# Two transformer layers: attention, gated MLP, routed experts, streamed weights

A Trainium2 kernel in raw Bass, and a series of changes to it. Each change is traced through the code, then its result is given.

The kernel streams weight units from HBM into `raw`, and ACT and DVE split each unit into a high part `whi` and a low part `wlo`, so that PE forms a precise product from three matmuls. Semaphores order the engines: `hi_ready`, `lo_ready` and `used` hand a unit from engine to engine, and `s_phase` separates the phases. In the MLP each block of 256 columns passes through 22 chunks; a chunk has two up products into banks 4 to 6, a `Silu` on ACT, a product on DVE, and a down product that PE issues one chunk later, or at the end of an `ffn_pe` call for its last chunk. While a block runs, the norm of the next block is spread over the `between` slots of its chunks: ACT squares, PE sums into `bank(7)`, ACT and DVE form the reciprocal root, and the scaled result waits in `xs`.

## The inputs

The reference program's inputs, by name, type and shape:

~~~text
x: float32 [1, 512, 1024]
c: float32 [1, 1024]
ctx: float32 [1, 256, 1024]
c_ctx: float32 [1024]
w_mod: float32 [2, 1024, 6144]
b_mod: float32 [2, 6144]
norm_g: float32 [2, 2, 1024]
a_w_in: float32 [1, 1024, 672]
a_g_cq: float32 [1, 256]
a_g_ckv: float32 [1, 128]
a_w_uq: float32 [1, 256, 1152]
a_w_ukv: float32 [1, 128, 1536]
a_g_q: float32 [1, 96]
a_g_k: float32 [1, 96]
a_w_out: float32 [1, 1024, 1024]
f_w_gate: float32 [1, 1024, 2816]
f_w_up: float32 [1, 1024, 2816]
f_w_down: float32 [1, 2816, 1024]
c_w_in: float32 [1, 1024, 3072]
c_g_q: float32 [1, 64]
c_g_k: float32 [1, 64]
c_rpb: float32 [1, 16, 15, 31]
c_w_out: float32 [1, 1024, 1024]
m_w_router: float32 [1, 1024, 8]
m_w_gate: float32 [1, 8, 1024, 1408]
m_w_up: float32 [1, 8, 1024, 1408]
m_w_down: float32 [1, 8, 1408, 1024]
~~~

## The kernel

This version passes the check below. Parts that the changes do not touch are left out, as marked.

~~~python
from contextlib import ExitStack
import numpy as np
import concourse.bass as bass
from concourse import mybir
F32 = mybir.dt.float32
F32R = mybir.dt.float32r
I32 = mybir.dt.int32
ALU = mybir.AluOpType
ACT = mybir.ActivationFunctionType
AX = mybir.AxisListType.X
ds = bass.ds
P = 128
D = 1024
KC = D // P
SEQ, CTX = 512, 256
T = SEQ + CTX
GRID_W, ROWS = 64, 8
EPS = 1e-6
A_HEADS, A_NOPE, A_ROPE, A_QK = 12, 64, 32, 96
A_QR, A_KVR = 256, 128
PAIRS0, PAIRS1 = A_HEADS // 2, 8
DH = 64
WIN_R, WIN_C = 8, 16
FF_CHUNKS = 22
EXPERTS, EX_CHUNKS = 8, 11
U = 1024
BIG = 1e30
BLK = 256
ITEMS = (2 * SEQ + EXPERTS * (BLK - 1)) // BLK
COLS = ITEMS + 1
BIAS_TILES = 7
LOCAL = [([0, 1], 0), ([0, 1, 2], 2), ([1, 2, 3], 2), ([2, 3], 5)]
TR_MOD0, N_MOD = 0, 16
TR_AIN = TR_MOD0 + N_MOD
TR_PAIR0 = TR_AIN + 2
TR_OUT0 = TR_PAIR0 + PAIRS0
TR_MLP = TR_OUT0 + 3
# ... lines 38 to 40 left out
TR_EXP = TR_OUT1 + 3
TR_END = TR_EXP + EXPERTS * EX_CHUNKS
LO0, USED0 = 4, 1
NPT = [2, 2]
class At:
    def __init__(self, units, fills):
        self.u, self.f = units, fills
# ... lines 48 to 60 left out
AT = plan()
NORM_AT = {"n0": 0, "n1": 1, "n2": 4, "n3": 5}
def build(nc, io, stop_after=None):
    ctx = ExitStack()
    with ctx:
        _build(nc, io, ctx, stop_after)
def _build(nc, io, ctx, stop_after):
    def sem(name):
        return ctx.enter_context(nc.semaphore(name))
    at = [(nc.sbuf_base + 63) // 64 * 64]
    def place(name, shape, dt, offset=None):
        size = int(np.prod(shape[1:])) * 4
        off = at[0] if offset is None else offset
        t = nc.alloc_sbuf_tensor_at(name, shape, dt, offset=off)
        if offset is None:
            at[0] += (size + 31) // 32 * 32
        return t
    class Area:
        def __init__(self, start):
            self.at = start
        def __call__(self, name, shape, dt=F32):
            t = place(name, shape, dt, self.at)
            self.at += (int(np.prod(shape[1:])) * 4 + 31) // 32 * 32
            return t
        def pair(self, name, shape):
            return self(name + "_hi", shape, F32R), self(name + "_lo", shape, F32R)
# ... lines 87 to 108 left out
    PS = ctx.enter_context(nc.psum_tensor("ps", [P, 8, 512], F32))
    def slot(s, a=0, b=1024):
        return PS[:, 2 * s:2 * s + 2, :].rearrange("p a b -> p (a b)")[:, a:b]
    def bank(b, a, n):
        return PS[:, b, a:a + n]
# ... lines 114 to 260 left out
    block = ctx.enter_context(nc.Block())
    def mm3(pe, out, w, x, first, last, skip=False):
        for n, (a, b) in enumerate(((0, 0), (0, 1), (1, 0))):
            ins = pe.matmul(out, w[a], x[b], start=first and n == 0, stop=last and n == 2,
                            skip_group_check=skip)
        return ins
    def pieces(n):
        return [(0, n)] if n <= 512 else [(0, 512), (512, n)]
    PHASES = {n: k for k, n in enumerate((
        "mods0", "norm0", "ain", "lat", "four", "att0", "split0", "out0", "mlp", "mods1", "norm1",
        "att1", "split1", "out1", "router", "moe"))}
    def phase_end(eng, name):
        eng.drain().then_inc(s_phase, 1)
        eng.wait_ge(s_phase, 4 * (PHASES[name] + 1))
    def three(row):
        return row.rearrange("p (r u) -> p r u", r=3)
    def all_of(t):
        return t[tuple(slice(None) for _ in t.shape)]
    CONSTS = (("ident", ident), ("ones", ones), ("cond", cond), ("bmod", bmod), ("ng", ng), ("gcol", gcol),
              ("ones96", ones96), ("ones64", ones64), ("onesr", onesr), ("half2", half2), ("hl_sum", hl_sum), ("eps", eps), ("qtab", qtab),
              ("ktab", ktab), ("xT", res))
    E_CONSTS = (("wr", wr), ("tri", tri), ("iot", iot), ("ltj", ltj), ("itn", itn), ("erow", erow))
    @block.sync
    def _(sp):
        for name, tile in CONSTS:
            sp.dma_start(all_of(tile), io[name]).then_inc(s_const, 16)
        W = io["stream"]
        def slots_split(units):
            for r in range(3):
                sp.wait_ge(lo_ready[r], LO0 + units[r])
        def load(row, s, done):
            sp.dma_start(raw[s][:, :, :], three(row)).then_inc(done[s], 16)
        def load_dyn(row, s, done):
            sp.dma_start((raw + [raw_m])[s][:, :, :], W[ds(row, 1)].rearrange("a p (r u) -> p (a r) u", r=3)
                         ).then_inc(done[s], 16)
# ... lines 296 to 320 left out
        def load_chunks(g0, row0, base):
            for c in range(EX_CHUNKS):
                sp.wait_ge(lo_ready[2], g0 + (base[2] + c + LO0 - (1 if c < 2 else 2)))
                sp.sem_inc(s_fetch, 1)
                load_dyn(row0 + c, c % 3, raw_full)
# ... lines 326 to 328 left out
        slots_split(AT["md1"].u)
        sp.wait_ge(s_phase, 4 * (PHASES["mlp"] + 1))
        load_mods(1)
        slots_split(AT["pr1"].u)
# ... lines 333 to 355 left out
        sp.wait_ge(s_phase, 4 * (PHASES["moe"] + 1))
        sp.dma_start(io["out"], res[:, :, 0:SEQ]).then_inc(s_out, 16)
        sp.wait_ge(s_out, 16)
    def hi_unit(act, r, src, cols, s, n_full, n_used):
        act.wait_ge((raw_full + [m_full3])[s], n_full * 16)
        act.wait_ge(used[r], n_used + USED0)
        act.activation(whi[r][:, 0:cols], src, ACT.Copy).then_inc(hi_ready[r], 1)
    def lo_unit(dve, r, src, cols, n):
        dve.wait_ge(hi_ready[r], n)
        dve.tensor_tensor(wlo[r][:, 0:cols], src, whi[r][:, 0:cols].bitcast(F32), ALU.subtract
                          ).then_inc(lo_ready[r], 1)
    def norm_pe(pe, nb, n, sq):
        SQ, SUM = nr[:2]
# ... lines 369 to 373 left out
    def norm_act(act, nb, src, n, sq, rs, z, xf, cols, dst_hi):
        SQ, SUM, STD, RSTD, Z, X, HI, LO = nr
        for k in range(KC):
            if k >= 2:
                act.wait_ge(SUM, nb * 8 + (k - 1))
            act.activation(sq[k % 2][:, 0:n], src(k), ACT.Square).then_inc(SQ, 1)
        act.wait_ge(SUM, nb * 8 + 8)
        act.activation(rs[:, 0:n], slot(3, 0, n), ACT.Sqrt, bias=eps[:, 0:1], scale=1.0 / D).then_inc(STD, 1)
        for k in range(KC):
            act.wait_ge(Z, nb * 8 + (k + 1))
            if dst_hi is None:
                if k >= 2:
                    act.wait_ge(e_sem["xt"], k - 1)
            elif k >= 2:
                act.wait_ge(LO, nb * 8 + (k - 1))
            parts = cols(k)
            for a, b, scale, shift in parts:
                ins = act.activation(xf[k % 2][:, a:b], z[k % 2][:, a:b], ACT.Identity, bias=shift, scale=scale)
            ins.then_inc(X, 1)
            if dst_hi is not None:
                act.wait_ge(X, nb * 8 + (k + 1))
                act.activation(dst_hi(k), xf[k % 2][:, 0:n], ACT.Copy).then_inc(HI, 1)
    def norm_dve(dve, nb, src, n, rs, z, xf, dst_hi, dst_lo):
        SQ, SUM, STD, RSTD, Z, X, HI, LO = nr
        dve.wait_ge(STD, nb + 1)
        dve.reciprocal(rs[:, 0:n], rs[:, 0:n]).then_inc(RSTD, 1)
        dve.wait_ge(RSTD, nb + 1)
        for k in range(KC + 1):
            if k < KC:
                if k >= 2:
                    dve.wait_ge(X, nb * 8 + (k - 1))
                dve.tensor_tensor(z[k % 2][:, 0:n], src(k), rs[:, 0:n], ALU.mult).then_inc(Z, 1)
            if k >= 1 and dst_lo is not None:
                dve.wait_ge(HI, nb * 8 + k)
                dve.tensor_tensor(dst_lo(k - 1), xf[(k - 1) % 2][:, 0:n], dst_hi(k - 1).bitcast(F32),
                                  ALU.subtract).then_inc(LO, 1)
    def res_all(k):
        return res[:, k, :]
    def res_lat(k):
        return res[:, k, 0:SEQ]
    def res_block(t):
        return lambda k: res[:, k, ds(t * BLK, BLK)]
    def cols_all(l):
        return lambda k: [(0, SEQ, nsc[:, l, 0, k, 0:1], mods[:, l, k, 0:1]),
                          (SEQ, T, nsc[:, l, 0, k, 1:2], mods[:, l, k, 1:2])]
    def cols_block(t):
        return lambda k: [(0, BLK, nscr[:, k, ds(t, 1)], nshr[:, k, ds(t, 1)])]
    def cols_moe(k):
        return [(0, SEQ, nsc[:, 1, 1, k, 0:1], mods[:, 1, 3 * KC + k, 0:1])]
    def ffn_pe(pe, nm, g0, base, N, ymode, y_start, y_stop, y_wait, x_wait=lambda k: None, between=lambda c: None):
        F = ff[nm]
        def down(c):
            pe.wait_ge(lo_ready[2], g0 + (base[2] + c + LO0 + 1))
            pe.wait_ge(F["h"], g0 + (c + 1))
            if c == 0:
                y_wait()
            first, last = y_start and c == 0, y_stop and c == EX_CHUNKS - 1
            if ymode == "channels":
                h = [t[:, 0:N] for t in hb[c % 3]]
                for m in range(KC):
                    o = bank(m // 2, (m % 2) * BLK, N)
                    for n, (a, b) in enumerate(((0, 0), (0, 1), (1, 0))):
                        ins = pe.matmul(o, (whi, wlo)[a][2][:, m * P:(m + 1) * P], h[b],
                                        start=first and n == 0 and m % 2 == 0, stop=last and n == 2,
                                        skip_group_check=True)
            else:
                for j in range(N // P):
                    for q in range(2):
                        ins = mm3(pe, bank(2 * j + q, 0, 512), [t[:, j * P:(j + 1) * P] for t in hb[c % 3]],
                                  [t[2][:, q * 512:(q + 1) * 512] for t in (whi, wlo)], first, last)
            ins.then_inc(used[2], 1)
        for c in range(EX_CHUNKS):
            pe.wait_ge(F["hm"], g0 + (c + 1))
            for r in range(2):
                pe.wait_ge(lo_ready[r], g0 + (base[r] + c + LO0 + 1))
                n = BLK if c == 0 else N
                for k in range(KC):
                    if c == 0 and r == 0:
                        x_wait(k)
                    ins = mm3(pe, bank(4 + c % 3, r * BLK, n),
                              [t[r][:, k * P:(k + 1) * P] for t in (whi, wlo)],
                              [t[:, k, 0:n] for t in xg], k == 0, k == KC - 1)
                ins.then_inc(used[r], 1)
            if c:
                down(c - 1)
            between(c)
        down(EX_CHUNKS - 1)
    def ffn_act(act, nm, g0, item, at_, N, then=lambda: None, between=lambda c: None):
        F = ff[nm]
        def hi(r, c):
            hi_unit(act, r, raw[c % 3][:, r, :], U, c % 3,
                    item * [4, 4, 3][c % 3] + (at_.f[c % 3] + c // 3 + 1), g0 + (at_.u[r] + c))
        hi(0, 0)
        hi(1, 0)
        then()
        for c in range(EX_CHUNKS):
            if c < EX_CHUNKS - 1:
                hi(0, c + 1)
            act.wait_ge(used[1], g0 + (at_.u[1] + c + 1 + USED0))
            act.activation(sg[c % 3][:, 0:N], bank(4 + c % 3, 0, N), ACT.Silu).then_inc(F["sg"], 1)
            if c < EX_CHUNKS - 1:
                hi(1, c + 1)
            act.wait_ge(F["hm"], g0 + (c + 3))
            act.activation(hb[c % 3][0][:, 0:N], hx[c % 3][:, 0:N], ACT.Copy).then_inc(F["hh"], 1)
            hi(2, c)
            between(c)
    def ffn_dve(dve, nm, g0, at_, N, then=lambda: None, between=lambda c: None):
        F = ff[nm]
        def lo(r, c):
            lo_unit(dve, r, raw[c % 3][:, r, :], U, g0 + (at_.u[r] + c + 1))
        lo(0, 0)
        lo(1, 0)
        then()
        for c in range(EX_CHUNKS):
            if c < EX_CHUNKS - 1:
                lo(0, c + 1)
            dve.wait_ge(F["sg"], g0 + (c + 1))
            dve.tensor_tensor(hx[c % 3][:, 0:N], sg[c % 3][:, 0:N], bank(4 + c % 3, BLK, N), ALU.mult
                              ).then_inc(F["hm"], 1)
            if c < EX_CHUNKS - 1:
                lo(1, c + 1)
            dve.wait_ge(F["hh"], g0 + (c + 1))
            dve.tensor_tensor(hb[c % 3][1][:, 0:N], hx[c % 3][:, 0:N], hb[c % 3][0][:, 0:N].bitcast(F32),
                              ALU.subtract).then_inc(F["h"], 1)
            lo(2, c)
            between(c)
    def next_norm_pe(pe, nb, g):
        g -= 1
        if 0 <= g < KC:
            pe.wait_ge(nr[0], nb * 8 + (g + 1))
            pe.matmul(bank(7, 0, BLK), ones[:, :], fn_sq[g % 2][:, 0:BLK], start=g == 0, stop=g == KC - 1
                      ).then_inc(nr[1], 1)
    def next_norm_act(act, nb, t, g):
        k = g - 11
        if g < KC:
            if g >= 2:
                act.wait_ge(nr[1], nb * 8 + (g - 1))
            act.activation(fn_sq[g % 2][:, 0:BLK], res_block(t)(g), ACT.Square).then_inc(nr[0], 1)
        elif g == 9:
            act.wait_ge(nr[1], nb * 8 + 8)
            act.activation(fn_rs[:, 0:BLK], bank(7, 0, BLK), ACT.Sqrt, bias=eps[:, 0:1], scale=1.0 / D
                           ).then_inc(nr[2], 1)
        elif 0 <= k < KC:
            act.wait_ge(nr[4], nb * 8 + (k + 1))
            a, b, scale, shift = cols_block(t)(k)[0]
            act.activation(xs[:, k, :], fn_z[k % 2][:, 0:BLK], ACT.Identity, bias=shift, scale=scale
                           ).then_inc(nr[5], 1)
    def next_norm_dve(dve, nb, t, g):
        k = g - 11
        if g == 10:
            dve.wait_ge(nr[2], nb + 1)
            dve.reciprocal(fn_rs[:, 0:BLK], fn_rs[:, 0:BLK]).then_inc(nr[3], 1)
        elif 0 <= k < KC:
            if k == 0:
                dve.wait_ge(nr[3], nb + 1)
            if k >= 2:
                dve.wait_ge(nr[5], nb * 8 + (k - 1))
            dve.tensor_tensor(fn_z[k % 2][:, 0:BLK], res_block(t)(k), fn_rs[:, 0:BLK], ALU.mult).then_inc(nr[4], 1)
    UNITS = [[512, 128, 128], [U, U, U]]
    ROLE_ORDER = (1, 0, 2)
    def pair_hi(act, l, i, s, fills, r):
        n = UNITS[l][r]
        hi_unit(act, r, raw[s][:, r, 0:n], n, s, fills + 1, i + AT[("pr0", "pr1")[l]].u[r])
    def pair_lo(dve, l, i, s, fills, r):
        n = UNITS[l][r]
        lo_unit(dve, r, raw[s][:, r, 0:n], n, i + (AT[("pr0", "pr1")[l]].u[r] + 1))
    def steps_of(l):
        out = []
        for h in range(2):
            if l == 0:
                out += [(h, b, list(range(6)), 512, None) for b in range(4)]
# ... lines 545 to 548 left out
    def operands(l):
        return (q0, k0, v0, p0, pt0, mix0) if l == 0 else (q1, k1, v1, p1, pt1, mix1)
    def att_pe(pe, l, i, before):
        A = a_sem[l]
        q, k, v, p, pt, mix = operands(l)
        steps = steps_of(l)
        J = len(steps)
# ... lines 556 to 569 left out
        def turn(j):
            tiles = steps[j][2]
            pe.wait_ge(A["p"], i * J + (j + 1))
            for n in range(len(tiles)):
                ins = pe.transpose(slot(j % 4, n * P, (n + 1) * P), p[j % 2][:, n * P:(n + 1) * P], ident[:, :])
            ins.then_inc(A["t"], 1)
# ... lines 576 to 590 left out
    def att_act(act, l, i, nxt):
        A = a_sem[l]
        q, k, v, p, pt, mix = operands(l)
        steps = steps_of(l)
        J = len(steps)
        npt = NPT[l]
        def out(j):
            h, b = steps[j][:2]
            act.wait_ge(A["o"], i * J + (j + 1 + npt))
            act.activation(mix[h * 64:(h + 1) * 64, ds(i, 1), b * P:(b + 1) * P],
                           slot(j % 4, 768, 896)[h * 64:(h + 1) * 64, :], ACT.Copy).then_inc(A["oev"], 1)
        for j in range(J + 3):
            if j >= 3:
# ... lines 604 to 626 left out
    def att_dve(dve, l, i, nxt):
        A = a_sem[l]
        q, k, v, p, pt, mix = operands(l)
        steps = steps_of(l)
        J = len(steps)
        npt = NPT[l]
        def turned(j):
            n = len(steps[j][2]) * P
            dve.wait_ge(A["hi"], i * J + (j + 1))
            dve.tensor_tensor(pt[j % npt][1][:, 0:n], slot(j % 4, 0, n), pt[j % npt][0][:, 0:n].bitcast(F32),
                              ALU.subtract).then_inc(A["lo"], 1)
        for j in range(J + 2):
            if j < J:
# ... lines 640 to 671 left out
    def att_pool(pool, l, i):
        A = a_sem[l]
        p = operands(l)[3]
        steps = steps_of(l)
        J = len(steps)
# ... lines 677 to 701 left out
    def norm_act_first(act, nb):
        for k in range(KC):
            if k >= 2:
                act.wait_ge(nr[1], nb * 8 + (k - 1))
            act.activation(fn_sq[k % 2][:, :], res_lat(k), ACT.Square).then_inc(nr[0], 1)
        act.wait_ge(nr[1], nb * 8 + 8)
        act.activation(fn_rs[:, :], slot(3, 0, SEQ), ACT.Sqrt, bias=eps[:, 0:1], scale=1.0 / D).then_inc(nr[2], 1)
    def turned_hi(act, k):
        act.wait_ge(e_sem["xt"], k + 1)
        act.activation(xt[0][:, :, k * P:(k + 1) * P], bank(k % 4, 0, 512).rearrange("p (b c) -> p b c", b=4),
                       ACT.Copy).then_inc(e_sem["xthi"], 1)
    def y_part(J, part):
        if J == 2:
            return slot(part), part, 0, D
        return bank(part, 0, 512), 0, part * 512, part * 512 + 512
    @block.tensor
    def _(pe):
# ... lines 719 to 723 left out
        def mods_pe(l):
            u = AT[("md0", "md1")[l]].u
            def turn_block(j, b):
                pe.wait_ge(m_row, j * 3 + (12 * l + b + 1 + 3))
                for n in range(4):
                    ins = pe.matmul(PS[:, 7, ds(j * 24 + (b * 4 + n) * 2, 2)], mrow[b][:, n * P:(n + 1) * P],
                                    hl_sum[:, :], start=True, stop=True)
                ins.then_inc(m_tr, 1)
            with pe.Fori(0, N_MOD // 4) as j:
                for b in range(3):
                    pe.wait_ge(m_row, j * 3 + (12 * l + b + 1))
                    for q in range(4):
                        t, r = (b * 4 + q) // 3, (b * 4 + q) % 3
                        pe.wait_ge(lo_ready[r], j * 4 + (LO0 + u[r] + t + 1))
                        for h in range(2):
                            for w in (whi, wlo):
                                ins = pe.matmul(bank(b, 0, 512), scond_hl[:, 2 * q + h, :],
                                                w[r][:, h * 512:(h + 1) * 512], start=q == 0 and h == 0 and w is whi,
                                                stop=q == 3 and h == 1 and w is wlo)
                        ins.then_inc(used[r], 1)
                    pe.drain().then_inc(m_blk, 1)
                    if b:
# ... lines 746 to 765 left out
        SQ, SUM = c_sem[0], c_sem[1]
# ... lines 767 to 863 left out
        n1 = NORM_AT["n1"]
        def block_pe(t, more):
            def between(c0):
                return lambda c: next_norm_pe(pe, t + (n1 + 1), c0 + c) if more else None
            ffn_pe(pe, "mlp", t * 22, AT["mlp"].u, BLK, "channels", True, False,
                   lambda: pe.wait_ge(y_evac, t + 1),
                   lambda k: pe.wait_ge(nr[7], t * 8 + (n1 * 8 + k + 1)), between(0))
            ffn_pe(pe, "mlp", t * 22 + 11, AT["mlp"].u, BLK, "channels", False, True, lambda: None,
                   between=between(11))
# ... lines 873 to 881 left out
        def pair1(i, nxt):
            A, u = a_sem[1], AT["pr1"].u
            def project(r, slot_, n, ks):
                for k in ks:
                    for a, b in pieces(n):
                        ins = mm3(pe, slot(slot_, a, b), [w[r][:, k * P:(k + 1) * P] for w in (whi, wlo)],
                                  [x[:, k, a:b] for x in xn], k == 0, k == KC - 1)
                return ins
            pe.wait_ge(A["oev"], i * 8 + 4)
            pe.wait_ge(lo_ready[1], i + (u[1] + LO0 + 1))
            project(1, 1, T, range(KC)).then_inc(used[1], 1)
            pe.wait_ge(lo_ready[0], i + (u[0] + LO0 + 1))
            project(0, 2, SEQ, range(2))
# ... lines 895 to 897 left out
            ins.then_inc(A["ks"], 1)
            project(0, 2, SEQ, range(2, KC)).then_inc(used[0], 1)
            pe.wait_ge(lo_ready[2], i + (u[2] + LO0 + 1))
            project(2, 3, T, range(KC)).then_inc(used[2], 1)
            pe.wait_ge(A["qsq"], i + 1)
            for b in range(4):
# ... lines 904 to 926 left out
        E = e_sem
        norm_pe(pe, NORM_AT["n3"], SEQ, fn_sq)
        pe.wait_ge(E["in"], 16 * len(E_CONSTS))
        for k in range(KC):
            pe.wait_ge(nr[5], (NORM_AT["n3"]) * 8 + k + 1)
            if k >= 4:
                pe.wait_ge(E["xtlo"], k - 3)
# ... lines 934 to 957 left out
        def item(it, N):
            J = N // P
# ... lines 960 to 971 left out
            ffn_pe(pe, "exp", it * EX_CHUNKS, AT["exp"].u, N, "slots", True, True,
                   lambda: pe.wait_ge(E["scev"], it * 8 + 4))
            gather(it + 1)
            pe.wait_ge(E["ylo"], it * 2 + 2)
# ... lines 976 to 986 left out
    def _(act):
# ... lines 988 to 991 left out
        act.wait_ge(s_scond, 2)
        act.activation(scond_hl[:, :, 0:2], scond[:, :, :], ACT.Copy).then_inc(s_scond, 1)
        def mods_act(l):
            name = ("md0", "md1")[l]
            u, f = AT[name].u, AT[name].f + [4 * l]
            with act.Fori(0, N_MOD // 4) as j:
                for b in range(3):
                    for q in range(4):
                        t, r = (b * 4 + q) // 3, (b * 4 + q) % 3
                        hi_unit(act, r, (raw + [raw_m])[t][:, r, :], U, t, j + (f[t] + 1), j * 4 + (u[r] + t))
                    act.wait_ge(m_blk, j * 3 + (12 * l + b + 1))
                    if 12 * l + b >= 3:
                        act.wait_ge(m_tr, j * 3 + (12 * l + b - 2))
                    act.activation(mrow[b][:, :], bank(b, 0, 512), ACT.Copy).then_inc(m_row, 1)
        mods_act(0)
        phase_end(act, "mods0")
        norm_act(act, 0, res_all, T, sqb, rstd, zb, xfb, cols_all(0), lambda k: xn[0][:, k, :])
        phase_end(act, "norm0")
        def linear_hi(nm, m):
            r, t = m % 3, m // 3
            hi_unit(act, r, raw[t][:, r, :], U, t, AT[nm].f[t] + 1, AT[nm].u[r] + t)
        for m in range(3):
            linear_hi("ain", m)
        for m in range(6):
            if m + 3 < 6:
                linear_hi("ain", m + 3)
            act.wait_ge(used[m % 3], USED0 + AT["ain"].u[m % 3] + m // 3 + 1)
            act.activation(plat[:, m, :], slot(m % 4, 0, T), ACT.Copy).then_inc(lin_evac, 1)
        phase_end(act, "ain")
        SQ, SUM, STD, X, HI, LO, KR = c_sem
# ... lines 1022 to 1029 left out
        for n, (dst, src) in enumerate(((cq[0][:, 0, :], l0_t[:, 0, :]), (cq[0][:, 1, :], l0_t[:, 1, :]),
                                        (ckv[0][:, :], l0_x[:, 1, :]))):
            act.wait_ge(X, n + 1)
            act.activation(dst, src, ACT.Copy).then_inc(HI, 1)
        phase_end(act, "lat")
        fa, fahi, falo, fev, fhi, flo = f_sem
        for ch in range(2):
            act.activation(ff_hl[0][:, ch, :], plat[:, 4 + ch, :], ACT.Copy).then_inc(fhi, 1)
        for m in range(3):
            linear_hi("four", m)
        for tb in range(6):
            act.wait_ge(fa, tb + 1)
            act.activation(four_a[0][:, tb, :], slot(tb % 4, 0, 512), ACT.Copy).then_inc(fahi, 1)
        for m in range(3, 6):
            linear_hi("four", m)
        act.wait_ge(used[2], USED0 + AT["four"].u[2] + 2)
        for ch in range(2):
            act.activation(mix0[:, 6 + ch, :], slot(ch, 0, T), ACT.Copy)
        phase_end(act, "four")
        def pair0(i, nxt):
            A, u = a_sem[0], AT["pr0"].u
            act.wait_ge(used[1], i + (u[1] + USED0 + 1))
            act.activation(sqk0[:, :], slot(2, 0, T), ACT.Square).then_inc(A["ksq"], 1)
            act.wait_ge(A["qm"], i + 1)
            act.activation(sqq0[:, 0, :], slot(0, 0, T), ACT.Square).then_inc(A["qsq"], 1)
            act.wait_ge(A["qx"], i * 2 + 1)
            act.activation(q0[0][:, 0, :], qx0[0][:, :], ACT.Copy).then_inc(A["qhi"], 1)
            act.wait_ge(A["ks"], i + 1)
            act.activation(rk0[:, :], slot(3, 0, T), ACT.Sqrt, bias=eps[:, 0:1], scale=1.0 / A_QK
                           ).then_inc(A["kstd"], 1)
            act.wait_ge(used[0], i + (u[0] + USED0 + 1))
            act.activation(sqq0[:, 1, :], slot(1, 0, T), ACT.Square).then_inc(A["qsq"], 1)
            act.wait_ge(used[2], i + (u[2] + USED0 + 1))
            act.activation(rqs[:, 0:12], slot(3, 1000, 1012), ACT.Sqrt, bias=eps[:, 1:2]).then_inc(A["rqs"], 1)
            act.activation(v0[0][:, :, :], slot(3, 0, T), ACT.Copy).then_inc(A["vhi"], 1)
            for h in range(2):
                act.wait_ge(A["kx"], i * 2 + (h + 1))
                if h == 0:
                    act.wait_ge(A["kd"], i + 1)
                act.activation(k0[0][:, h, :], kx0[h][:, :], ACT.Copy).then_inc(A["khi"], 1)
            act.wait_ge(A["qx"], i * 2 + 2)
            act.activation(q0[0][:, 1, :], qx0[1][:, :], ACT.Copy).then_inc(A["qhi"], 1)
            att_act(act, 0, i, nxt)
        for r in ROLE_ORDER:
            pair_hi(act, 0, 0, 0, AT["pr0"].f[0], r)
        pairs(act, 0, pair0)
        phase_end(act, "att0")
        for k in range(KC):
            act.activation(mix0_hl[0][:, k, :], mix0[:, k, :], ACT.Copy).then_inc(mx_hi, 1)
        phase_end(act, "split0")
        for m in range(8):
            linear_hi("out0", m)
        phase_end(act, "out0")
        n1 = NORM_AT["n1"]
        norm_act(act, n1, lambda k: res[:, k, 0:BLK], BLK, fn_sq, fn_rs, fn_z, fn_x,
                 lambda k: [(0, BLK, nscr[:, k, 0:1], nshr[:, k, 0:1])], lambda k: xg[0][:, k, :])
        def block_act(t, more):
            def between(c0):
                return lambda c: next_norm_act(act, t + (n1 + 1), t + 1, c0 + c) if more else None
            ffn_act(act, "mlp", t * 22, t * 2, AT["mlp"], BLK, between=between(0))
            ffn_act(act, "mlp", t * 22 + 11, t * 2 + 1, AT["mlp"], BLK, between=between(11))
        with act.Fori(0, 2) as t:
            block_act(t, True)
            act.wait_ge(used[1], t * 22 + (AT["mlp"].u[1] + USED0 + 22))
            for k in range(KC):
                act.activation(xg[0][:, k, :], xs[:, k, :], ACT.Copy).then_inc(nr[6], 1)
        block_act(2, False)
        phase_end(act, "mlp")
        mods_act(1)
        phase_end(act, "mods1")
        norm_act(act, NORM_AT["n2"], res_all, T, sqb, rstd, zb, xfb, cols_all(1), lambda k: xn[0][:, k, :])
        phase_end(act, "norm1")
        def pair1(i, nxt):
            A, u = a_sem[1], AT["pr1"].u
            act.wait_ge(used[1], i + (u[1] + USED0 + 1))
            act.activation(sq1[:, :], slot(1, 0, T), ACT.Square).then_inc(A["ksq"], 1)
            act.wait_ge(A["ks"], i + 1)
            act.activation(rk1[:, :], slot(0, 0, T), ACT.Sqrt, bias=eps[:, 0:1], scale=1.0 / DH
                           ).then_inc(A["kstd"], 1)
            act.wait_ge(used[0], i + (u[0] + USED0 + 1))
            act.activation(sqq1[:, :], slot(2, 0, SEQ), ACT.Square).then_inc(A["qsq"], 1)
            act.wait_ge(A["kx"], i + 1)
            act.activation(k1[0][:, :], rk1[:, :], ACT.Copy).then_inc(A["khi"], 1)
            act.wait_ge(A["qx"], i + 1)
            for h in range(2):
                rows = slice(h * 64, h * 64 + 64)
                ins = act.activation(q1[0][rows, h, :], qx1[rows, :], ACT.Copy)
            ins.then_inc(A["qhi"], 1)
            act.wait_ge(used[2], i + (u[2] + USED0 + 1))
            act.activation(sq1[:, :], slot(3, 0, T), ACT.Copy).then_inc(A["vc"], 1)
            act.wait_ge(A["rq"], i + 1)
            act.activation(rqs[:, 0:8], slot(2, 1000, 1008), ACT.Sqrt, bias=eps[:, 2:3]).then_inc(A["rqs"], 1)
            act.wait_ge(A["vt"], i + 1)
            act.activation(v1[0][:, :, :], slot(3, 0, T), ACT.Copy).then_inc(A["vhi"], 1)
            att_act(act, 1, i, nxt)
        for r in ROLE_ORDER:
# ... lines 1126 to 1128 left out
        for k in range(KC):
            act.activation(mix1_hl[0][:, k, :], mix1[:, k, :], ACT.Copy).then_inc(mx_hi, 1)
        phase_end(act, "split1")
        for m in range(8):
            linear_hi("out1", m)
        phase_end(act, "out1")
        E = e_sem
# ... lines 1136 to 1150 left out
        def gathered_hi(g, ks):
            for k in ks:
                act.wait_ge(E["gmt"], g * 8 + (k + 1))
                act.activation(xg[0][:, k, :], bank(5 + k % 3, 0, BLK), ACT.Copy).then_inc(E["xhi"], 1)
        def item(it, N):
            J = N // P
            def turned_selection():
                act.wait_ge(E["sc"], it + 1)
                for j in range(J):
                    ins = act.activation(gt[:, j, :], bank(7 - j, 0, 512), ACT.Copy)
                ins.then_inc(E["gt"], 1)
            ffn_act(act, "exp", it * EX_CHUNKS, it, AT["exp"], N, turned_selection)
            act.wait_ge(used[2], it * EX_CHUNKS + (AT["exp"].u[2] + USED0 + EX_CHUNKS))
            for part in range(2):
                yb, j, a, b = y_part(J, part)
                act.activation(yx[part][:, a:b], yb, ACT.Copy, scale=wslot[:, j:j + 1]).then_inc(E["yx"], 1)
                act.wait_ge(E["yx"], it * 2 + (part + 1))
                act.activation(yhl[0][:, j, a:b], yx[part][:, a:b], ACT.Copy).then_inc(E["yhi"], 1)
                gathered_hi(it + 1, range(2) if part == 0 else range(2, KC))
        gathered_hi(0, range(KC))
# ... lines 1171 to 1173 left out
    def _(dve):
# ... lines 1175 to 1184 left out
        def link(ins):
            chain[0] += 1
            ins.then_inc(s_chain, 1)
            dve.wait_ge(s_chain, chain[0])
# ... lines 1189 to 1194 left out
        def mods_dve(l):
            u = AT[("md0", "md1")[l]].u
            with dve.Fori(0, N_MOD // 4) as j:
                for n in range(12):
                    t, r = n // 3, n % 3
                    lo_unit(dve, r, (raw + [raw_m])[t][:, r, :], U, j * 4 + (u[r] + t + 1))
            dve.wait_ge(m_tr, 12 * l + 12)
            link(dve.tensor_tensor(mods[:, l, :, :], bank(7, 0, 96).rearrange("p (s c) -> p s c", c=2),
                                   bmod[:, l, :].unsqueeze(2).broadcast_to([P, 48, 2]), ALU.add))
            for n in range(2):
                sc = mods[:, l, (3 * n + 1) * KC:(3 * n + 2) * KC, :]
                link(dve.tensor_scalar(nsc[:, l, n, :, :], sc, 1.0, None, ALU.add))
                link(dve.tensor_tensor(nsc[:, l, n, :, :], nsc[:, l, n, :, :],
                                       ng[:, l, n, :].unsqueeze(2).broadcast_to([P, KC, 2]), ALU.mult))
# ... lines 1209 to 1212 left out
        def linear_lo(nm, m):
            r, t = m % 3, m // 3
            lo_unit(dve, r, raw[t][:, r, :], U, AT[nm].u[r] + t + 1)
# ... lines 1216 to 1218 left out
        SQ, SUM, STD, X, HI, LO, KR = c_sem
# ... lines 1220 to 1236 left out
        for n, (src, g, rs, dst, hi, lo) in enumerate(vals):
            dve.wait_ge(HI, n + 1)
            dve.tensor_tensor(lo, dst, hi.bitcast(F32), ALU.subtract).then_inc(LO, 1)
        phase_end(dve, "lat")
        fa, fahi, falo, fev, fhi, flo = f_sem
        for ch in range(2):
            dve.wait_ge(fhi, ch + 1)
            dve.tensor_tensor(ff_hl[1][:, ch, :], plat[:, 4 + ch, :], ff_hl[0][:, ch, :].bitcast(F32),
                              ALU.subtract).then_inc(flo, 1)
        for m in range(3):
            linear_lo("four", m)
        for tb in range(6):
            dve.wait_ge(fahi, tb + 1)
            dve.tensor_tensor(four_a[1][:, tb, :], slot(tb % 4, 0, 512), four_a[0][:, tb, :].bitcast(F32),
                              ALU.subtract).then_inc(falo, 1)
        for m in range(3, 6):
            linear_lo("four", m)
# ... lines 1254 to 1256 left out
            def queries(h):
                dve.wait_ge(A["qsq"], i * 2 + (h + 1))
                dve.tensor_tensor(qx0[h][:, :], slot(h, 0, T), csg[:, :], ALU.mult).then_inc(A["qx"], 1)
# ... lines 1260 to 1289 left out
            dve.wait_ge(mx_hi, k + 1)
            dve.tensor_tensor(mix0_hl[1][:, k, :], mix0[:, k, :], mix0_hl[0][:, k, :].bitcast(F32), ALU.subtract)
        phase_end(dve, "split0")
        def out_dve(nm, l, parts):
            for m in range(3):
                linear_lo(nm, m)
            for m in range(8):
                dve.wait_ge(used[m % 3], USED0 + AT[nm].u[m % 3] + m // 3 + 1)
                for n, (a, b, s) in enumerate(parts):
                    ins = dve.scalar_tensor_tensor(out=res[:, m, a:b], in0=slot(m % 4, a, b),
                                                   scalar=mods[:, l, 2 * KC + m, s:s + 1], in1=res[:, m, a:b],
                                                   op0=ALU.mult, op1=ALU.add)
                ins.then_inc(lin_evac, 1)
                if m + 3 < 8:
                    linear_lo(nm, m + 3)
        out_dve("out0", 0, [(0, SEQ, 0), (SEQ, T, 1)])
        for dst, src in ((nscr, nsc[:, 0, 1, :, :]), (nshr, mods[:, 0, 3 * KC:4 * KC, :]),
                         (ngtr, mods[:, 0, 5 * KC:6 * KC, :])):
            for t, s in enumerate((0, 0, 1)):
                dve.tensor_copy(dst[:, :, t], src[:, :, s])
        phase_end(dve, "out0")
        n1 = NORM_AT["n1"]
        norm_dve(dve, n1, lambda k: res[:, k, 0:BLK], BLK, fn_rs, fn_z, fn_x,
                 lambda k: xg[0][:, k, :], lambda k: xg[1][:, k, :])
        def block_dve(t, more):
            def between(c0):
                return lambda c: next_norm_dve(dve, t + (n1 + 1), t + 1, c0 + c) if more else None
            def output():
                dve.wait_ge(used[2], t * 22 + (AT["mlp"].u[2] + USED0 + 22))
                for m in range(KC):
                    ins = dve.scalar_tensor_tensor(
                        out=res[:, m, ds(t * BLK, BLK)], in0=bank(m // 2, (m % 2) * BLK, BLK),
                        scalar=ngtr[:, m, ds(t, 1)], in1=res[:, m, ds(t * BLK, BLK)], op0=ALU.mult, op1=ALU.add)
                ins.then_inc(y_evac, 1)
            ffn_dve(dve, "mlp", t * 22, AT["mlp"], BLK, between=between(0))
            ffn_dve(dve, "mlp", t * 22 + 11, AT["mlp"], BLK, between=between(11))
            if more:
                for k in range(KC):
                    dve.wait_ge(nr[6], t * 8 + ((n1 + 1) * 8 + k + 1))
                    dve.tensor_tensor(xg[1][:, k, :], xs[:, k, :], xg[0][:, k, :].bitcast(F32), ALU.subtract
                                      ).then_inc(nr[7], 1)
            output()
        with dve.Fori(0, 2) as t:
            block_dve(t, True)
        block_dve(2, False)
        phase_end(dve, "mlp")
        mods_dve(1)
        phase_end(dve, "mods1")
        norm_dve(dve, NORM_AT["n2"], res_all, T, rstd, zb, xfb, lambda k: xn[0][:, k, :], lambda k: xn[1][:, k, :])
        phase_end(dve, "norm1")
        for t in q1:
            dve.tensor_copy(t[64:128, 0, :].rearrange("p (a b) -> p a b", b=64),
                            ones64[64:128, 0:64].unsqueeze(1).broadcast_to([64, 8, 64]))
            ins = dve.tensor_copy(t[0:64, 1, :].rearrange("p (a b) -> p a b", b=64),
                                  ones64[0:64, 64:128].unsqueeze(1).broadcast_to([64, 8, 64]))
        ins.then_inc(s_zero, 1)
        dve.wait_ge(s_zero, 1)
        def pair1(i, nxt):
            A, u = a_sem[1], AT["pr1"].u
            dve.wait_ge(A["o"], i * 8 + NPT[1])
            dve.wait_ge(A["kstd"], i + 1)
            dve.reciprocal(rk1[:, :], rk1[:, :]).then_inc(A["rk"], 1)
            dve.wait_ge(A["rk"], i + 1)
            dve.scalar_tensor_tensor(out=rk1[:, :], in0=slot(1, 0, T), scalar=gcol[:, 7:8], in1=rk1[:, :],
                                     op0=ALU.mult, op1=ALU.mult).then_inc(A["kx"], 1)
            dve.wait_ge(A["qsq"], i + 1)
            dve.tensor_scalar(qx1[:, :], slot(2, 0, SEQ), gcol[:, 6:7], None, ALU.mult).then_inc(A["qx"], 1)
            dve.wait_ge(A["khi"], i + 1)
            dve.tensor_tensor(k1[1][:, :], rk1[:, :], k1[0][:, :].bitcast(F32), ALU.subtract).then_inc(A["klo"], 1)
            dve.wait_ge(A["qhi"], i + 1)
            for h in range(2):
# ... lines 1361 to 1380 left out
        E = e_sem
# ... lines 1382 to 1384 left out
        def turned_lo(k):
            dve.wait_ge(E["xthi"], k + 1)
            dve.tensor_tensor(xt[1][:, :, k * P:(k + 1) * P], bank(k % 4, 0, 512).rearrange("p (b c) -> p b c", b=4),
                              xt[0][:, :, k * P:(k + 1) * P].bitcast(F32), ALU.subtract).then_inc(E["xtlo"], 1)
        for k in range(KC):
            if k >= 2:
                dve.wait_ge(nr[5], n3 * 8 + k - 1)
            dve.tensor_tensor(fn_z[k % 2][:, :], res_lat(k), fn_rs[:, :], ALU.mult).then_inc(nr[4], 1)
            if k >= 2:
                turned_lo(k - 2)
# ... lines 1395 to 1409 left out
        dve.tensor_tensor(wexp[:, :, :], lg[:, :, :], lmax[:, :].unsqueeze(2).broadcast_to([P, 4, 8]),
                          ALU.subtract).then_inc(E["exps"], 1)
        dve.wait_ge(E["exps"], 2)
        dve.wait_ge(E["sel"], 1)
# ... lines 1414 to 1431 left out
        def of_item(dst, vec):
            link(dve.tensor_tensor(oneb[:, :, :], oneh[:, :, :], vec[:, :].unsqueeze(1).broadcast_to([P, COLS, 8]),
                                   ALU.mult))
            link(dve.reduce_sum(dst, oneb[:, :, :], AX))
# ... lines 1436 to 1455 left out
        def selection(g):
            for b in range(4):
                ins = dve.tensor_scalar(gm[:, b, :], iot[:, :], posi[:, b, ds(g, 1)], None, ALU.is_equal)
            ins.then_inc(E["gm"], 1)
        def gathered_lo(g, ks):
            for k in ks:
                dve.wait_ge(E["xhi"], g * 8 + (k + 1))
                dve.tensor_tensor(xg[1][:, k, :], bank(5 + k % 3, 0, BLK), xg[0][:, k, :].bitcast(F32),
                                  ALU.subtract).then_inc(E["xlo"], 1)
        def item(it, N):
            J = N // P
            def next_selection():
                dve.wait_ge(E["ws"], it + 1)
                dve.tensor_copy(wslot[:, 0:J], bank(5, 0, J)).then_inc(E["wsc"], 1)
                dve.wait_ge(E["sc"], it + 1)
                selection(it + 1)
# ... lines 1472 to 1478 left out
            for m in range(KC):
                dve.wait_ge(E["sct"], it * 8 + (m + 1))
                dve.scalar_tensor_tensor(out=res[:, m, 0:SEQ], in0=bank(m % 4, 0, 512),
                                         scalar=mods[:, 1, 5 * KC + m, 0:1], in1=res[:, m, 0:SEQ],
                                         op0=ALU.mult, op1=ALU.add).then_inc(E["scev"], 1)
        selection(0)
        gathered_lo(0, range(KC))
# ... lines 1486 to 1488 left out
    def _(pool):
        for name in ("mods0", "norm0", "ain", "lat", "four"):
            phase_end(pool, name)
        def pair0(i, nxt):
            A = a_sem[0]
            def queries_lo(h):
                pool.wait_ge(A["qhi"], i * 2 + (h + 1))
                pool.tensor_tensor(q0[1][:, h, :], qx0[h][:, :], q0[0][:, h, :].bitcast(F32), ALU.subtract
                                   ).then_inc(A["qlo"], 1)
# ... lines 1498 to 1508 left out
def _unit(w, m):
    k = w.shape[0] // P
    return w[:, m * P:(m + 1) * P].reshape(k, P, P).transpose(1, 0, 2).reshape(P, k * P)
def _swap(n):
    return np.arange(n) ^ 1
def layout(x, c, ctx, c_ctx, w_mod, b_mod, norm_g, a_w_in, a_g_cq, a_g_ckv, a_w_uq, a_w_ukv, a_g_q, a_g_k,
# ... lines 1515 to 1530 left out
    g[:, 4] = np.tile(a_g_k[0][0:64], 2)
    rope = a_g_k[0][64:]
    g[:, 5] = np.concatenate([rope[sw], rope[sw], rope, rope])
    g[:, 6] = np.tile(c_g_q[0], 2)
    g[:, 7] = np.tile(c_g_k[0], 2)
# ... lines 1536 to 1556 left out
    a["eps"] = np.tile(np.array([EPS, A_QK * EPS, DH * EPS], f), (P, 1))
# ... lines 1558 to 1562 left out
    sin[:, 0:SEQ] = np.repeat(np.sin(ang).T, 2, axis=0) * np.tile([-1.0, 1.0], 16)[:, None]
# ... lines 1564 to 1566 left out
    def triple(*units):
        t = np.zeros((P, 3, U), f)
        for n, u in enumerate(units):
            t[:, n, 0:u.shape[1]] = u
        rows.append(t.reshape(P, 3 * U))
    def triples(units):
        for n in range(0, len(units), 3):
            triple(*units[n:n + 3])
    def mod_units(w):
        return [np.concatenate([w[(2 * q + h) * P:(2 * q + h + 1) * P, b * 512:(b + 1) * 512] for h in range(2)],
                               axis=1) for b in range(12) for q in range(4)]
# ... lines 1578 to 1635 left out
    a["iot"] = np.tile(np.arange(BLK, dtype=f), (P, 1))
    a["ltj"] = np.tile(np.tril(np.ones((8, 8), f), -1), (P, 1, 1))
    a["itn"] = np.tile(np.arange(COLS, dtype=f), (P, 1))
    a["erow"] = np.tile(TR_EXP + EX_CHUNKS * np.arange(8, dtype=f), (P, 1))
    return {k: np.ascontiguousarray(v, dtype=f) for k, v in a.items()}, order
def kernel(**inputs):
# ... lines 1642 to 1645 left out
    io = {n: nc.dram_tensor(n, v.shape, F32, kind="ExternalInput").ap() for n, v in arrays.items()}
    io["out"] = nc.dram_tensor("out", (P, KC, SEQ), F32, kind="ExternalOutput").ap()
# ... lines 1648 to 1654 left out
~~~

## The check

Each version is built for the chip and then run in the instruction-level simulator with its race detector on. The run must end, and the outputs must be finite and agree with the reference within bounds. A version can fail by a data race (a PSUM bank conflict among them), a semaphore race, a deadlock, NaN or inf, wrong values, a read of memory that it has not written, or a refusal by the build. The simulator fills memory that was never written with NaN and refuses most reads of bytes that still belong to an earlier tile.

## Change 1, to the kernel above

~~~diff
--- before.py
+++ after.py
@@ -454,9 +454,9 @@
                               [t[r][:, k * P:(k + 1) * P] for t in (whi, wlo)],
                               [t[:, k, 0:n] for t in xg], k == 0, k == KC - 1)
                 ins.then_inc(used[r], 1)
+            between(c)
             if c:
                 down(c - 1)
-            between(c)
         down(EX_CHUNKS - 1)
     def ffn_act(act, nm, g0, item, at_, N, then=lambda: None, between=lambda c: None):
         F = ff[nm]
@@ -498,18 +498,17 @@
             lo(2, c)
             between(c)
     def next_norm_pe(pe, nb, g):
-        g -= 1
-        if 0 <= g < KC:
+        if g < KC:
             pe.wait_ge(nr[0], nb * 8 + (g + 1))
             pe.matmul(bank(7, 0, BLK), ones[:, :], fn_sq[g % 2][:, 0:BLK], start=g == 0, stop=g == KC - 1
                       ).then_inc(nr[1], 1)
     def next_norm_act(act, nb, t, g):
-        k = g - 11
+        k = g - 10
         if g < KC:
             if g >= 2:
                 act.wait_ge(nr[1], nb * 8 + (g - 1))
             act.activation(fn_sq[g % 2][:, 0:BLK], res_block(t)(g), ACT.Square).then_inc(nr[0], 1)
-        elif g == 9:
+        elif g == 8:
             act.wait_ge(nr[1], nb * 8 + 8)
             act.activation(fn_rs[:, 0:BLK], bank(7, 0, BLK), ACT.Sqrt, bias=eps[:, 0:1], scale=1.0 / D
                            ).then_inc(nr[2], 1)
@@ -519,8 +518,8 @@
             act.activation(xs[:, k, :], fn_z[k % 2][:, 0:BLK], ACT.Identity, bias=shift, scale=scale
                            ).then_inc(nr[5], 1)
     def next_norm_dve(dve, nb, t, g):
-        k = g - 11
-        if g == 10:
+        k = g - 10
+        if g == 9:
             dve.wait_ge(nr[2], nb + 1)
             dve.reciprocal(fn_rs[:, 0:BLK], fn_rs[:, 0:BLK]).then_inc(nr[3], 1)
         elif 0 <= k < KC:
~~~

The change issues `between(c)` ahead of `down(c - 1)` in `ffn_pe`, and runs every stage of the next block's norm after the squares one chunk earlier on PE, ACT and DVE. Two things are to be checked: whether `bank(7)` holds all eight sums when the `Sqrt` at `g == 8` reads it, and whether ACT can reach the `nr[0]` count that `next_norm_pe` awaits without the `down(c - 1)` queued behind that wait.

After the change, chunk `c` on PE calls `next_norm_pe` with `g = c`. For `g` 0 to 7 one matmul goes into `bank(7, 0, BLK)` and adds one to `nr[1]`. The `Sqrt` at `g == 8` stands behind `act.wait_ge(nr[1], nb * 8 + 8)`, which asks for all eight counts. The first place holds.

In the first block `nb` is 2. PE's `between(0)` needs `nr[0]` at 17. ACT supplies it after `hi(2, 0)`, which asks `used[2]` for a count already present before the block.

In chunk 1 PE issues both up products, then `between(1)` waits for `nr[0]` at 18. The `down(0)` call now comes after that wait. ACT issues square 1 in its own `between(1)`, behind `hi(2, 1)`, which waits for `used[2]` at `AT["mlp"].u[2] + 1 + USED0`. The count stands one short, and the missing increment is the `ins.then_inc(used[2], 1)` of `down(0)`. PE waits for square 1, square 1 waits for `down(0)`, and `down(0)` is queued behind PE's wait.

Verdict: it deadlocks.

Result: the version deadlocked.

~~~text
DeadlockException: Deadlock detected!
simulate(): machine quiescent with 11 timeline(s) still parked — deadlock:
  Core 0: ACT waits for PE, PE waits for ACT.
  The program has branches, so an instruction said to be still to come may never run.
  Core 0: ACT is stuck at I-12183 (Activation, kernel.py:362): used2 (Sem120) is 29 and must be >= 30. PE I-3684 (Matmult, kernel.py:436) would add 1, but comes 27 instructions after I-3653, where PE is stuck; 75 more instructions would add to it.
  Core 0: PE is stuck at I-3653 (Matmult, kernel.py:503): norm_sq (Sem121) is 17 and must be >= 18. ACT I-12160 (Activation, kernel.py:510) adds 1 on each pass of its loop, and ACT is stuck in that loop at I-12183; 23 more instructions would add to it.
[cut]
~~~

## Change 2, to the kernel above

~~~diff
--- before.py
+++ after.py
@@ -498,18 +498,17 @@
             lo(2, c)
             between(c)
     def next_norm_pe(pe, nb, g):
-        g -= 1
-        if 0 <= g < KC:
+        if g < KC:
             pe.wait_ge(nr[0], nb * 8 + (g + 1))
             pe.matmul(bank(7, 0, BLK), ones[:, :], fn_sq[g % 2][:, 0:BLK], start=g == 0, stop=g == KC - 1
                       ).then_inc(nr[1], 1)
     def next_norm_act(act, nb, t, g):
-        k = g - 11
+        k = g - 10
         if g < KC:
             if g >= 2:
                 act.wait_ge(nr[1], nb * 8 + (g - 1))
             act.activation(fn_sq[g % 2][:, 0:BLK], res_block(t)(g), ACT.Square).then_inc(nr[0], 1)
-        elif g == 9:
+        elif g == 8:
             act.wait_ge(nr[1], nb * 8 + 8)
             act.activation(fn_rs[:, 0:BLK], bank(7, 0, BLK), ACT.Sqrt, bias=eps[:, 0:1], scale=1.0 / D
                            ).then_inc(nr[2], 1)
@@ -519,8 +518,8 @@
             act.activation(xs[:, k, :], fn_z[k % 2][:, 0:BLK], ACT.Identity, bias=shift, scale=scale
                            ).then_inc(nr[5], 1)
     def next_norm_dve(dve, nb, t, g):
-        k = g - 11
-        if g == 10:
+        k = g - 10
+        if g == 9:
             dve.wait_ge(nr[2], nb + 1)
             dve.reciprocal(fn_rs[:, 0:BLK], fn_rs[:, 0:BLK]).then_inc(nr[3], 1)
         elif 0 <= k < KC:
~~~

The change runs every stage of the next block's norm after the squares one chunk earlier on PE, ACT and DVE, leaving `between(c)` after `down(c - 1)` in `ffn_pe`. Two things are to be checked: whether the `nr[0]` count that `next_norm_pe` awaits in chunk `c` depends only on PE work already issued, and whether the `Sqrt`, `reciprocal` and `fn_z` steps each follow the value they read.

In chunk `c`, 0 to 7, PE waits for `nr[0]` at `nb * 8 + (c + 1)`, the count of ACT's square `c`. ACT issues that square behind the `Silu`, which needs `used[1]` from chunk `c`, and behind `hi(2, c)`, which for `c >= 1` needs `used[2]` from `down(c - 1)`. PE has issued both before its `between(c)`. For `g >= 2` the square also needs `nr[1]` at `nb * 8 + (g - 1)`, the sum of `g - 2`, issued two chunks earlier. So nothing that PE awaits depends on later PE work.

The `Sqrt` at `g == 8` asks for eight `nr[1]` counts, and PE issues sums 0 to 7 in chunks 0 to 7. It raises `nr[2]`, awaited by the `reciprocal` at `g == 9`, whose `nr[3]` is awaited by the first `fn_z` at `g == 10`, where `k = g - 10` is 0. ACT's `xs` step uses the same `k` and waits for `nr[4]` at `nb * 8 + (k + 1)`. The last `k`, 7, falls at `g` 17, inside the 22 chunks. Each step waits for the value that it reads.

Verdict: it passes the check.

Result: the version passed the check.

## Change 3, to the kernel above

~~~diff
--- before.py
+++ after.py
@@ -448,8 +448,6 @@
                 pe.wait_ge(lo_ready[r], g0 + (base[r] + c + LO0 + 1))
                 n = BLK if c == 0 else N
                 for k in range(KC):
-                    if c == 0 and r == 0:
-                        x_wait(k)
                     ins = mm3(pe, bank(4 + c % 3, r * BLK, n),
                               [t[r][:, k * P:(k + 1) * P] for t in (whi, wlo)],
                               [t[:, k, 0:n] for t in xg], k == 0, k == KC - 1)
~~~

The change removes the `x_wait(k)` call from `ffn_pe`, so PE no longer waits on `nr[7]` before its first matmuls on `xg` in each MLP block. Two things are to be checked: whether the remaining `lo_ready[0]` wait for chunk 0 places those matmuls after every DVE write of `xg[1]`, and whether it also places them after every ACT write of `xg[0]`.

In chunk 0 of a block PE waits for `lo_ready[0]` at `g0 + (base[0] + c + LO0 + 1)`, the count that DVE's `lo(0, 0)` raises. In the first block DVE runs `norm_dve` before it, with eight `dst_lo` writes into `xg[1]`. For the next two blocks the eight subtractions into `xg[1][:, k, :]` stand at the end of the preceding `block_dve`, followed by `output()`. Either way `lo(0, 0)` is queued after all eight. The Trainium skill's VectorE page says that a Vector operation that reads what the one just before it wrote can see stale columns, and that one intervening Vector operation removes this. Here `lo(0, 0)`, over 1024 columns, stands between the last subtraction and PE's read, and PE waits for its completion. The first place holds.

ACT writes `xg[0]` through `dst_hi(k)` in the first norm and through the copies from `xs` later, and each write raises `nr[6]`. DVE waits for the matching count, `nb * 8 + k` in `norm_dve` or `t * 8 + ((n1 + 1) * 8 + k + 1)` in `block_dve`, before each subtraction. The eighth subtraction therefore follows all eight ACT writes, and `lo(0, 0)` follows it. One wait covers both halves.

Verdict: it passes the check.

Result: the version passed the check.

## Change 4, on top of change 2

~~~diff
--- before.py
+++ after.py
@@ -454,9 +454,9 @@
                               [t[r][:, k * P:(k + 1) * P] for t in (whi, wlo)],
                               [t[:, k, 0:n] for t in xg], k == 0, k == KC - 1)
                 ins.then_inc(used[r], 1)
+            between(c)
             if c:
                 down(c - 1)
-            between(c)
         down(EX_CHUNKS - 1)
     def ffn_act(act, nm, g0, item, at_, N, then=lambda: None, between=lambda c: None):
         F = ff[nm]
@@ -498,7 +498,8 @@
             lo(2, c)
             between(c)
     def next_norm_pe(pe, nb, g):
-        if g < KC:
+        g -= 1
+        if 0 <= g < KC:
             pe.wait_ge(nr[0], nb * 8 + (g + 1))
             pe.matmul(bank(7, 0, BLK), ones[:, :], fn_sq[g % 2][:, 0:BLK], start=g == 0, stop=g == KC - 1
                       ).then_inc(nr[1], 1)
~~~

The change issues `between(c)` ahead of `down(c - 1)` in `ffn_pe` and has `next_norm_pe` sum the square of the previous chunk, leaving the ACT and DVE schedules alone. Two things are to be checked: whether ACT can issue the awaited square without the `down(c - 1)` still queued on PE, and whether the `Sqrt` at `g == 8` can get its eighth `nr[1]` count.

With `g -= 1`, PE's `between(c)`, for `c` 1 to 8, waits for `nr[0]` at `nb * 8 + c`, the count of square `c - 1`. ACT issues that square in its `between(c - 1)`, behind `hi(2, c - 1)`, which for `c >= 2` needs `used[2]` from `down(c - 2)`. PE issued `down(c - 2)` in chunk `c - 1`, before the wait. The square's own wait, for `c - 1 >= 2`, is on the sum of `c - 3`, issued in PE's `between(c - 2)`. The `down(c - 1)` queued behind the wait is first needed by `hi(2, c)`, which ACT reaches after square `c - 1`. No circle forms.

PE issues sums 0 to 7 in chunks 1 to 8, so the eighth stands in `between(8)`, ahead of `down(7)`. It waits for square 7, issued in ACT's `between(7)`. ACT reaches the `Sqrt` at `g == 8` only after `hi(2, 8)`, which waits for `down(7)`. The Trainium skill's TensorE page states that matmuls complete in program order, so sum 7 is complete by then and `nr[1]` has reached `nb * 8 + 8`. The `reciprocal` at `g == 9` follows through `nr[2]`.

Verdict: it passes the check.

Result: the version passed the check.
